# A change to a kernel

A Trainium2 kernel in raw Bass. Each change is traced through the code before it is run; then its result is given, and at the end why.

## The inputs

From the reference program:

~~~python
D_MODEL = 2048
BATCH = 1
SEQ = 512
DEPTH = 1
DEC_BATCH = 8
DEC_SEQ = 1
PAST_LEN = 256
PAGE_SIZE = 128
H_ATT = 8
DK_ATT = 64
DV_ATT = 128
H_RNN = 8
DK_RNN = 128
DV_RNN = 128
D_ATT = H_ATT * DV_ATT
D_RNN = H_RNN * DV_RNN
D_MIX = D_ATT + D_RNN
QK_ATT_W = H_ATT * 2 * DK_ATT
RNN_K_W = H_RNN * DK_RNN
IN_WIDTHS = (QK_ATT_W, QK_ATT_W, D_ATT, RNN_K_W, RNN_K_W, D_RNN, D_RNN)
D_IN = QK_ATT_W * 2 + D_ATT + RNN_K_W * 2 + D_RNN * 2
D_FF = 5632
CONV_W = 3
D_PLE = 256
ROPE_THETA = 10000.0
EPS = 1e-6
Q_BLOCK = 128
RNN_CHUNK = 16
NEG_INF = -1e30
kernel_name = "hymba_diffattn_hgrn2_convffn_step"
~~~

The reference program's inputs, by name, type and shape:

~~~text
x_prompt: float32 [1, 512, 2048]
x_sample: float32 [8, 1, 2048]
p_prompt: float32 [1, 1, 512, 256]
p_sample: float32 [1, 8, 1, 256]
cache_k: float32 [1, 20, 128, 8, 128]
cache_v: float32 [1, 20, 128, 8, 128]
state_rnn: float32 [1, 8, 8, 128, 128]
state_ffn_conv: float32 [1, 8, 2, 5632]
page_table: int32 [8, 2]
norm_mix: float32 [1, 2048]
w_in: float32 [1, 2048, 7168]
q_norm: float32 [1, 64]
k_norm: float32 [1, 64]
lam_q1: float32 [1, 64]
lam_k1: float32 [1, 64]
lam_q2: float32 [1, 64]
lam_k2: float32 [1, 64]
att_out_norm: float32 [1, 128]
rnn_out_norm: float32 [1, 128]
lower_bounds: float32 [2, 1024]
w_out: float32 [1, 2048, 2048]
norm_ffn: float32 [1, 2048]
w_gate: float32 [1, 2048, 5632]
w_up: float32 [1, 2048, 5632]
conv_w: float32 [1, 3, 5632]
conv_b: float32 [1, 5632]
w_down: float32 [1, 5632, 2048]
norm_ple: float32 [1, 2048]
w_ple_gate: float32 [1, 2048, 2048]
w_ple_proj: float32 [1, 256, 2048]
~~~

## The kernel

This version passes the check below. Parts that the changes do not touch are left out, as marked.

~~~python
from contextlib import ExitStack
import numpy as np
import concourse.bass as bass
from concourse import mybir
F32 = mybir.dt.float32
F32R = mybir.dt.float32r
I32 = mybir.dt.int32
ALU = mybir.AluOpType
ACT = mybir.ActivationFunctionType
AX = mybir.AxisListType
P = 128
D = 2048
SEQ = 512
NS = 8
T = SEQ + NS
# ... lines 16 to 19 left out
HEADS = 8
DK = 64
PAGE = 128
PAGES = 2
NPG = NS * PAGES
# ... lines 25 to 31 left out
SUB = 32
SUBS = P // SUB
# ... lines 34 to 50 left out
C_RNN = C_OUT + KT
C_FFN = C_OUT + OUT_CHUNKS
# ... lines 53 to 77 stand in the diff
    def place(self, names):
        names = list(names) + (["pad"] if len(names) % 2 else [])
# ... lines 80 to 82 left out
        self.padded = names[-1] == "pad"
    def close(self, times):
        self.base = [b + times * self.per for b in self.start]
    def last(self, it):
        return 1, it * self.per + self.start[1]
# ... lines 88 to 94 left out
    def task(self, name, it=0):
        b, i = self.at[name]
        return b, it * self.per + (self.start[b] + i + 1)
ROWS_A = {"norm_mix": 0, "norm_ffn": 16, "norm_ple": 32, "lb0": 48, "lb1": 56, "q": 64, "k": 65, "att": 66, "rnn": 67}
# ... lines 99 to 117 left out
def constants():
# ... lines 119 to 124 left out
    swap = np.zeros((P, P), np.float32)
# ... lines 126 to 144 left out
    pad = np.zeros((P, NS, NS, 2), np.float32)
# ... lines 146 to 156 left out
def program(nc, a, o):
    ctx = ExitStack()
    early, heads, late = ExitStack(), ExitStack(), ExitStack()
# ... lines 160 to 174 left out
    sq_sum = sb("sq_sum", [P, T])
    sqx = sb("sqx", [P, 2, T])
    pad_out = sb("pad_out", [32, 1])
    def K(name):
        at, w = _K[name]
        return const[:, at:at + w] if at < NKEPT else tables[:, at - NKEPT:at - NKEPT + w]
    def vec(row, n=1):
        return vecs[:, row:row + n]
# ... lines 183 to 194 left out
    score = hb("score", [P, 2, SEQ])
    wgt = hb("wgt", [P, SEQ])
    wT = hb("wT", [P, 10, P])
    k_pages = hb("k_pages", [P, NPG, P])
    k_nat = hb("k_nat", [P, 5, P])
    v_nat = hb("v_nat", [P, 5, P])
    coef = hb("coef", [16, 1])
    lb = hb("lb", [P, HEADS])
    oml = hb("oml", [P, HEADS])
    lbt = hb("lbt", [P, 3, HEADS])
    gain_a = hb("gain_a", [P, 1])
# ... lines 206 to 213 stand in the diff
    row_sum = hb("row_sum", [P, 2])
    row_inv = hb("row_inv", [P, 2])
# ... lines 216 to 220 left out
    w_sum = hb("w_sum", [P, NPG])
# ... lines 222 to 226 left out
    oT = hb("oT", [P, T])
    mix_a = hb("mix_a", [P, T])
    mix_r = hb("mix_r", [P, T])
    r_o = hb("r_o", [P, T])
    r_g = r_o
    z_f = hb("z_f", [P, T])
    z_i = hb("z_i", [P, T])
    z_r = hb("z_r", [P, T])
    z_g = hb("z_g", [P, T])
    r_k = hb("r_k", [P, T])
# ... lines 237 to 240 left out
    r_qm = hb("r_qm", [P, SEQ])
# ... lines 242 to 246 left out
    i_nat = hb("i_nat", [P, 5, P])
    ks_nat = hb("ks_nat", [NS, P])
    kh_nat = hb("kh_nat", [P, 4, P])
    intra = hb("intra", [P, 4, P])
    state = hb("state", [P, BLOCKS_T, P])
    s_state = hb("s_state", [P, NS, P])
# ... lines 253 to 290 left out
    full = [sem(f"scratch{i}_full") for i in range(2)]
    free = [sem(f"scratch{i}_free") for i in range(2)]
    S = {}
    def flag(name):
        if name not in S:
            S[name] = sem(name)
        return S[name]
    def two(ap):
        return ap.rearrange("p (a b) -> p a b", a=2)
    def flat(ap):
        return ap.rearrange("p a b -> p (a b)")
    def m_wide(b):
        return M[b][:, :, 0:TH]
# ... lines 304 to 307 left out
    scratch = Scratch()
# ... lines 309 to 318 left out
        scratch.base = [0, 0]
# ... lines 320 to 322 left out
        for plan, (h0, h1) in zip(plans, spans):
# ... lines 324 to 339 left out
    def evacuated(name, h):
        blk = BLOCKS.index(name)
        g = blk % 2
        return g_sum[g], h * PER_HEAD[g] + (blk // 2 + 1)
    def read(name, it):
        b, v = scratch.task(name, it)
        return free[b], v
    block = ctx.enter_context(nc.Block())
    @block.sync
    def _(sp):
# ... lines 350 to 362 left out
        def setup():
# ... lines 364 to 385 left out
            for n, name in enumerate(("lam_q1", "lam_k1", "lam_q2", "lam_k2")):
                sp.dma_start(lamv[:, n, :], a[name].to_broadcast([P, DK])).then_inc(flag("lam_in"), 16)
# ... lines 388 to 402 left out
        def step(plan, it, h, r, pages):
            attention = any("ssq_q" in x for x in plan)
            recurrence = any("ssq_r" in x for x in plan)
            for s in range(HALVES):
                if attention and (not isinstance(h, int) or s >= 2 * EARLY_CHUNKS):
                    weights(h, s)
                if not attention and s % 2 == 0:
                    j = s // 2
                    if j >= 2:
                        load(C_OUT + j, j % 2, w_out, 0, KC, j * P)
                    if j == 2:
                        for k in range(HEADS - 1):
# ... lines 415 to 427 stand in the diff
                if attention and s == 18:
                    b, v = scratch.task("pages1", it)
                    sp.wait_ge(full[b], v)
# ... lines 431 to 440 stand in the diff
                setup()
                for n in range(NPG):
                    pages.append(sp.value_load(pages_sb[0:1, n:n + 1], min_val=0, max_val=a["cache_k"].shape[1] - 1))
            elif what == "heads":
                plan, h0, h1 = arg
                if h0 == 0:
                    step(plan, 0, 0, None, pages)
                elif h1 == HEADS:
# ... lines 449 to 454 left out
                    sp.wait_ge(flag("mix_a_out"), (HEADS - 1) * 16)
# ... lines 456 to 468 left out
            elif what == "out":
# ... lines 470 to 474 left out
                sp.wait_ge(flag("s_state_out"), HEADS * 16)
# ... lines 476 to 502 left out
            elif what == "ple":
                with sp.Fori(0, KT // 2) as m:
                    for j in range(6):
# ... lines 506 to 508 left out
                        else:
                            n = KT - 2 * GATE_TILES
                            load(c, j % 2, w_pg, 2 * GATE_TILES, n, col)
                            sp.dma_start(w_raw[:, j % 2, n:GATE_TILES, :], w_pp[:, :, bass.ds(col, P)]).then_inc(w_landed[j % 2], 16)
# ... lines 513 to 517 left out
    def _(pe):
# ... lines 519 to 523 left out
        def task(name, it, waits=(), counts=(), reads=()):
            b, v = scratch.task(name, it)
            if not isinstance(v, int) or v >= 2:
                pe.wait_ge(free[b], v - 1)
            others = [scratch.at[x][1] for x in reads if scratch.at[x][0] != b]
            if others:
                last = [x for x in reads if scratch.at[x] == (1 - b, max(others))][0]
                pe.wait_ge(*read(last, it))
            for f, n in waits:
                pe.wait_ge(flag(f), n)
            for sem_, n in counts:
                pe.wait_ge(sem_, n)
            return b
# ... lines 537 to 540 left out
        def wide(name, it, waits, lhsT, rhs):
            wide_into(task(name, it, waits), lhsT, rhs)
# ... lines 543 to 546 left out
        def small(name, it, h, r):
            n = None if h is None else h + 1
            m = None if r is None else r + 1
# ... lines 550 to 560 stand in the diff
                for y in range(8):
                    mm = turn(M[b][:, y // 4, (y % 4) * P:(y % 4 + 1) * P], k_pages[:, i * 8 + y, :], P)
                mm.then_inc(full[b], 1)
            elif name in ("v_nat", "k_nat", "i_nat"):
                if name == "v_nat":
                    b = task(name, it, [], [evacuated("v", h)])
# ... lines 567 to 608 left out
            elif name == "s_turn":
                b = task(name, it, [], (), ["s_out"])
                turn(M[b][:, 0, 0:NS], s_o[:, :], NS).then_inc(full[b], 1)
            elif name == "att_out":
                b = task(name, it, [], (), ["w2", "w3", "v_nat"])
                for i in range(4):
                    for j in range(i + 1):
# ... lines 616 to 622 stand in the diff
                    mm = turn(M[b][:, 0, j * P:(j + 1) * P], r_kh[:, j * P:(j + 1) * P], P)
                mm.then_inc(full[b], 1)
            elif name == "intra":
                b = task(name, it, [("r_km_done", m), ("r_qm_done", m)])
                for j in range(BLOCKS_T):
                    for i in range(SUBS):
# ... lines 629 to 656 left out
        def pad(it):
            if scratch.padded:
                b = task("pad", it)
                pe.matmul(M[b][0:32, 0, 0:64], ident[:, 0:32], ident[:, 0:64], start=True, stop=True).then_inc(full[b], 1)
        def step(plan, it, h, r):
            for s in range(HALVES):
                if h is not None:
                    j = s // 2
                    c = h * HEAD_CHUNKS + j
                    blk, g = j // 2, (j // 2) % 2
                    if s % 2 == 0:
                        split_ready(c)
                    if s % 4 == 0:
                        product_free(g, h * PER_HEAD[g] + blk // 2)
                    mm = part(g, j % 2, (s % 2) * 4, (s % 4) * 4, 4, s % 4 == 0, s % 4 == 3, act2,
                              ("act_lo_ready", (s % 4) * 4 + 1) if r is None and s < 4 else None)
                    if s % 2 == 1:
                        mm.then_inc(w_used, 1)
                if h is None:
                    n = s // 2
                    if s % 2 == 0:
                        split_ready(C_OUT + n)
                        product_free(n % 2, g_out[n % 2] + n // 2)
                    mm = part(n % 2, n % 2, (s % 2) * 4, (s % 2) * 4, 4, s % 2 == 0, s % 2 == 1, act2,
                              ("act_lo_ready", KT + 1 + (s % 2) * 4) if n == 0 else None)
                    if s % 2 == 1:
                        mm.then_inc(w_used, 1)
                if r is None and s == 4:
                    sum_of_squares(SUM_EARLY)
                    pe.wait_ge(flag("tables_in"), 16)
                for name in plan[s]:
                    small(name, it, h, r)
            pad(it)
# ... lines 690 to 694 left out
        def part(g, slot, j0, k0, n, first, last, x, wait_k=None, wait_last=None):
            return passes(G[g], slot, j0, k0, n, first, last, x, wait_k, wait_last)
        def passes(out, slot, j0, k0, n, first, last, x, wait_k=None, wait_last=None):
# ... lines 698 to 726 left out
        def visit(what, arg):
# ... lines 728 to 750 left out
            elif what == "heads":
                plan, h0, h1 = arg
# ... lines 753 to 844 left out
    def _(act):
# ... lines 846 to 850 left out
        def take(name, it, waits=()):
            b, v = scratch.task(name, it)
            act.wait_ge(full[b], v)
            for f, n in waits:
                act.wait_ge(flag(f), n)
# ... lines 856 to 886 stand in the diff
                func(kT[:, i * 4:(i + 1) * 4, 0:PAST], pages_view(b), ACT.Copy).then_inc(free[b], 1)
            elif name in ("k_nat", "v_nat"):
                dst, outs = (k_nat, ("k_prompt", "k_sample")) if name == "k_nat" else (v_nat, ("v_prompt", "v_sample"))
                b = take(name, it)
                if not isinstance(h, int):
                    act.wait_ge(flag(f"{name}_out"), h * 32)
                act.activation(dst[:, 0:4, :], M[b][:, 0, :].rearrange("p (j d) -> p j d", j=4), ACT.Copy)
                act.activation(dst[0:NS, 4, :], M[b][0:NS, 1, 0:P], ACT.Copy).then_inc(free[b], 1)
                act.wait_ge(free[b], scratch.task(name, it)[1])
                pr = o[outs[0]][0, 0].rearrange("g t h d -> t g h d")[:, :, bass.ds(h, 1), :].rearrange("t g h d -> t g (h d)")
                act.dma_start(pr, dst[:, 0:4, :]).then_inc(flag(f"{name}_out"), 16)
                sa = o[outs[1]][0, :, 0, bass.ds(h, 1), :].rearrange("b h d -> b (h d)")
                act.dma_start(sa, dst[0:NS, 4, :]).then_inc(flag(f"{name}_out"), 16)
# ... lines 900 to 907 left out
            elif name.startswith("late_score"):
# ... lines 909 to 911 left out
                func(score[:, 1, 0:w], score[:, 1, 0:w], ACT.Copy, scale=row_lam[:, 0:1]).then_inc(flag("second_done"), 1)
# ... lines 913 to 923 left out
            elif name == "s_turn":
                b = take(name, it)
                func(oT[:, SEQ:T], M[b][:, 0, 0:NS], ACT.Copy).then_inc(free[b], 1)
            elif name == "att_out":
                b = take(name, it)
                func(oT[:, 0:SEQ], M[b][:, 0, :], ACT.Copy).then_inc(free[b], 1)
# ... lines 930 to 936 stand in the diff
                func(i_nat[0:NS, 4, :], M[b][0:NS, 1, 0:P], ACT.Copy)
                func(ks_nat[:, :], M[b][0:NS, 1, P:2 * P], ACT.Copy).then_inc(free[b], 1)
            elif name == "kh_nat":
                b = take(name, it)
                func(kh_nat[:, :, :], M[b][:, 0, :].rearrange("p (j d) -> p j d", j=4), ACT.Copy).then_inc(free[b], 1)
            elif name == "rnn":
                b = take(name, it)
                func(r_o[:, 0:SEQ], M[b][:, 0, :], ACT.Copy).then_inc(free[b], 1)
            elif name == "s_rnn":
                b = take(name, it)
                func(r_o[:, SEQ:T], M[b][:, 0, 0:NS], ACT.Copy).then_inc(free[b], 1)
# ... lines 948 to 954 stand in the diff
            act.dma_start(mix_d[bass.ds(row, 1), :, :].rearrange("k p t -> p (k t)"), tile[:, :]).then_inc(flag(f"{name}_out"), 16)
        def mixed(k, src):
            func(act_hi[:, k, :], src, ACT.Copy).then_inc(flag("act_hi_ready"), 1)
        def mixed_back(k):
            act.wait_ge(flag(f"mix_in{k}"), 16)
            mixed(k, xT[:, k, :])
        def step(plan, it, h, r):
            for s in range(HALVES):
# ... lines 963 to 965 left out
                        mixed_back(k)
# ... lines 967 to 1001 stand in the diff
                if h is not None and s == 4:
                    act.wait_ge(*evacuated("q", h))
# ... lines 1004 to 1030 stand in the diff
        def squares(n, slot, src):
            if not isinstance(n, int) or n >= 2:
                act.wait_ge(flag("sq_sum_done"), n - 1)
            func(sqx[:, slot, :], src, ACT.Square).then_inc(flag("squares"), 1)
        def norm(b, v):
            act.wait_ge(full[b], v)
            func(two(R[:, :]), m_wide(b), ACT.Ln, scale=1.0 / D, bias=K("eps")).then_inc(free[b], 1)
            act.wait_ge(free[b], v)
            func(R[:, :], R[:, :], ACT.Exp, scale=-0.5).then_inc(flag("R_ready"), 1)
        def write_x(t0, t1, *tasks):
            for name in tasks:
                act.wait_ge(*read(name, 0))
            act.dma_start(xt_d.rearrange("k p t -> p k t")[:, :, t0:t1], xT0[:, :, t0:t1]).then_inc(flag("xT_written"), 16)
        norm_task = None
        def visit(what, arg):
            nonlocal norm_task
            if what == "early":
# ... lines 1048 to 1055 left out
                act.wait_ge(*read("rows_a", 0))
                act.wait_ge(*read("rows_b", 0))
# ... lines 1058 to 1074 left out
            elif what == "heads":
                plan, h0, h1 = arg
# ... lines 1077 to 1150 left out
            elif what == "ple":
# ... lines 1152 to 1165 left out
                def ple(m, x, before, last=False):
# ... lines 1167 to 1175 left out
                    func(gate[:, :], gate[:, :], ACT.Sigmoid).then_inc(flag("gate_done"), 1)
# ... lines 1177 to 1187 left out
    def _(dve):
# ... lines 1189 to 1192 left out
        def take(name, it, waits=()):
            b, v = scratch.task(name, it)
            dve.wait_ge(full[b], v)
            for f, n in waits:
                dve.wait_ge(flag(f), n)
            return b
        def scaled(g, z, n):
# ... lines 1200 to 1203 left out
            dve.tensor_tensor(z[:, 0:TA], z[:, 0:TA], low_part[:, :], ALU.add).then_inc(g_sum[g], 1)
        def added(g, x, n):
            dve.tensor_tensor(x, high_sums(G[g]), x, ALU.add).then_inc(g_low[g], 1)
            dve.wait_ge(g_low[g], n)
            dve.tensor_tensor(x[:, 0:TA], low_sums(G[g]), x[:, 0:TA], ALU.add).then_inc(g_free[g], 1)
        def evacuate(name, h, z):
            blk = BLOCKS.index(name)
            dve.wait_ge(w_used, h * HEAD_CHUNKS + 2 * blk + 2)
            scaled(blk % 2, z[:, :], h * PER_HEAD[blk % 2] + (blk // 2 + 1))
# ... lines 1213 to 1222 stand in the diff
                z, dst, i, sig = (z_q, q_rot, 1, "q_rot_done") if name == "rot_q" else (z_k, k_rot, 2, "k_rot_done")
                b = take(name, it)
                dve.tensor_tensor(two(rot[:, :]), m_wide(b), two(K("sin")), ALU.mult).then_inc(free[b], 1)
                dve.wait_ge(free[b], scratch.task(name, it)[1])
                dve.wait_ge(flag("cos_done"), h * 2 + i)
                dve.tensor_tensor(dst[:, :], z[:, :], rot[:, :], ALU.add).then_inc(flag(sig), 1)
                dve.wait_ge(flag(sig), n)
                if name == "rot_q":
                    dve.tensor_tensor(q_pad[:, :, :], q_rot[:, SEQ:T].unsqueeze(2).broadcast_to([P, NS, 16]),
                                      K("pad_q").rearrange("p (b c) -> p b c", b=NS), ALU.mult).then_inc(flag("q_pad_done"), 1)
                else:
                    dve.tensor_copy(kT[:, :, PAST:PAST + 1].rearrange("p b o -> p (b o)"), k_rot[:, SEQ:T]).then_inc(flag("kT_new_done"), 1)
            elif name == "v_nat":
                dve.wait_ge(*evacuated("v", h))
# ... lines 1237 to 1266 left out
            elif name == "s_score":
# ... lines 1268 to 1271 left out
                dve.wait_ge(*read(name, it))
# ... lines 1273 to 1278 left out
                dve.tensor_scalar(new_w[0:16, :], K("pairs")[0:16, :], s_p[:, PAST:PAST + 1], None, ALU.mult).then_inc(flag("new_w_done"), 1)
            elif name == "s_prob":
                b = take(name, it)
                dve.tensor_reduce(w_sum[:, :], M[b][:, 0, 0:32].rearrange("p (x w) -> p x w", w=2), AX.X, ALU.add).then_inc(flag("w_sum_done"), 1)
                dve.tensor_copy(new_v[0:16, :], M[b][0:16, 1, 0:P]).then_inc(free[b], 1)
                dve.wait_ge(flag("w_sum_done"), n)
                wp = w_pad[:, :, :].rearrange("p (b g) c -> p b g c", g=PAGES)
                for g in range(PAGES):
# ... lines 1287 to 1295 stand in the diff
                dve.wait_ge(free[b], scratch.task(name, it)[1])
                dve.tensor_tensor(intra[:, :, :], intra[:, :, :],
                                  K("pairs_in").unsqueeze(1).broadcast_to([P, BLOCKS_T, P]), ALU.mult).then_inc(flag("intra_done"), 1)
            elif name == "upd":
                b = take(name, it, [("exp_b", m)])
# ... lines 1301 to 1311 left out
                dve.wait_ge(*read("i_nat", it))
                dve.tensor_tensor(s_iexp[:, :, :], i_nat[0:NS, 4:5, :].broadcast_to([NS, NS, P]),
                                  K("delta_p")[0:NS, :].unsqueeze(2).broadcast_to([NS, NS, P]), ALU.mult).then_inc(flag("s_iexp_done"), 1)
            elif name == "s_upd":
                b = take(name, it, [("f_s_done", m), ("s_state_in", r * 16 + 16)])
                for y in range(NS):
# ... lines 1318 to 1327 stand in the diff
            for s in range(HALVES):
                if h is not None and s % 4 == 0 and s > 0:
                    name = BLOCKS[s // 4 - 1]
                    evacuate(name, h, {"q": z_q, "k": z_k, "v": z_v, "f": z_f, "i": z_i, "r": z_r}[name])
                if r is not None and s == 0:
                    evacuate("g", r, z_g)
                if h is None and s % 2 == 0 and s > 0:
                    out_sum(s // 2 - 1)
                if h is None and s == 0:
                    for k in range(4):
                        mixed(k, xT[:, k, :])
# ... lines 1339 to 1372 stand in the diff
                                      rs[:, :, MID:MID + 1].broadcast_to([P, SEQ // SUB, SUB]), ALU.subtract).then_inc(flag("b_mid"), 1)
                    for i in range(SUBS):
                        w, mid = (i + 1) * SUB, i * SUB + MID
# ... lines 1376 to 1386 stand in the diff
        def out_sum(n):
            dve.wait_ge(w_used, C_OUT + n + 1)
            dve.wait_ge(flag(f"x_back{n}"), 16)
            added(n % 2, xT[:, n, :], g_out[n % 2] + (n // 2 + 1))
        def operand(k, src, gain, n):
            dve.wait_ge(flag("act_hi_ready"), n)
            dve.scalar_tensor_tensor(act_lo[:, k, :], src, gain, act_hi[:, k, :].bitcast(F32), ALU.mult, ALU.subtract).then_inc(flag("act_lo_ready"), 1)
        def add_squares(n, slot):
# ... lines 1395 to 1397 left out
            dve.tensor_tensor(sq_sum[:, :], sq_sum[:, :], sqx[:, slot, :], ALU.add).then_inc(flag("sq_sum_done"), 1)
        def zero_sum(n):
            dve.memset(sq_sum[:, :], 0.0).then_inc(flag("sum_zeroed"), 1)
            dve.wait_ge(flag("sum_zeroed"), n)
        def pad(it):
            if scratch.padded:
                b = take("pad", it)
                dve.tensor_copy(pad_out[:, :], M[b][0:32, 0, 0:1]).then_inc(free[b], 1)
        def visit(what, arg):
            if what == "early":
# ... lines 1408 to 1411 left out
                dve.wait_ge(*read("rows_a", 0))
                dve.wait_ge(*read("rows_b", 0))
# ... lines 1414 to 1418 left out
                dve.wait_ge(*read("x31", 0))
# ... lines 1420 to 1456 left out
            elif what == "heads":
                plan, h0, h1 = arg
# ... lines 1459 to 1540 left out
            elif what == "ple":
                def ple(m, x, first=False, last=False):
# ... lines 1543 to 1559 left out
                    dve.tensor_tensor(gate[:, 0:TA], gate[:, 0:TA], low_part[:, :], ALU.add).then_inc(flag("pp_done"), 1)
# ... lines 1561 to 1564 left out
                    dve.tensor_tensor(y_t[:, x, :], column(xT, n), gate[:, :], ALU.add).then_inc(flag("y_done"), 1)
# ... lines 1566 to 1571 left out
                ple(KT // 2 - 1, 1, last=True)
        phases(visit)
# ... lines 1574 to 1594 stand in the diff
                for name in ("xs", "x31", "x30"):
                    pool.wait_ge(*read(name, 0))
                for i in range(POOL_TILES):
                    x = xT0[:, SUM_EARLY + i, :]
                    dst = sq_sum if i == 0 else sq_pool
                    if i > 0:
                        pool.wait_ge(flag("pool_sum"), 2 * i - 1)
                    nc.gpsimd.tensor_tensor(dst[:, :], x, x, ALU.mult).then_inc(flag("pool_sum"), 1)
                    if i > 0:
                        pool.wait_ge(flag("pool_sum"), 2 * i)
                        nc.gpsimd.tensor_tensor(sq_sum[:, :], sq_sum[:, :], sq_pool[:, :], ALU.add).then_inc(flag("pool_sum"), 1)
# ... lines 1606 to 1609 left out
                nc.gpsimd.memset(new_w[:, :], 0.0).then_inc(flag("zeros_set"), 1)
                nc.gpsimd.memset(new_v[:, :], 0.0).then_inc(flag("zeros_set"), 1)
# ... lines 1612 to 1623 stand in the diff
        "norm_mix", "w_in", "q_norm", "k_norm", "lam_q1", "lam_k1", "lam_q2", "lam_k2", "att_out_norm", "rnn_out_norm",
        "lower_bounds", "w_out", "norm_ffn", "w_gate", "w_up", "conv_w", "conv_b", "w_down", "norm_ple", "w_ple_gate",
# ... lines 1626 to 1652 left out
~~~

## The check

Each version is built for the chip and then run in the instruction-level simulator with its race detector on. The run must end, and the outputs must be finite and agree with the reference within bounds. A version can fail by a data race, a semaphore race, a deadlock, NaN or inf, wrong values, a read of memory that it has not written, or a refusal by the build. The simulator fills memory that was never written with NaN and refuses most reads of bytes that still belong to an earlier tile.

## Change 1, to the kernel above

~~~diff
--- before.py
+++ after.py
@@ -53,25 +53,27 @@
 C_PLE = C_FFN + GROUPS * GROUP_CHUNKS
 C_END = C_PLE + PLE_CHUNKS
 ATTENTION = {
-    6: ["ssq_q"], 8: ["rot_q"], 10: ["ssq_k"],
-    12: ["rot_k"], 13: ["pages0"], 14: ["pages1", "v_nat"], 15: ["k_nat", "score0"],
-    16: ["s_score"], 17: ["score1"], 18: ["w0"], 19: ["s_prob", "score2", "w1"],
-    21: ["score3"], 22: ["w2"], 24: ["w3", "s_out"], 25: ["s_turn", "att_out"], 27: ["ssq_a"],
+    10: ["ssq_q", "ssq_k"], 12: ["pages0"], 13: ["pages1", "rot_q"], 14: ["rot_k"], 15: ["v_nat", "k_nat"],
+    16: ["score0", "s_score"], 17: ["score1"], 18: ["w0"], 19: ["s_prob", "score2", "w1"],
+    21: ["score3"], 22: ["w2"], 24: ["w3", "s_out"], 25: ["s_turn"], 27: ["att_out"],
 }
 RECURRENCE = {
-    3: ["i_nat"], 7: ["kh_nat"], 9: ["upd"], 11: ["intra"], 14: ["rnn"], 16: ["s_upd"], 18: ["s_rnn"], 20: ["ssq_r"],
+    0: ["i_nat"], 1: ["kh_nat"], 2: ["upd"], 3: ["intra"], 5: ["rnn"], 7: ["s_upd"], 8: ["s_rnn"], 11: ["ssq_r", "ssq_a"],
+}
+RECURRENCE_ALONE = {
+    0: ["ssq_a", "i_nat", "kh_nat", "upd", "intra"], 3: ["rnn"], 5: ["s_upd"], 7: ["s_rnn"], 10: ["ssq_r"],
 }
 HALVES = 2 * HEAD_CHUNKS
-K_PAGES_AT = {True: {10: range(NPG)}, False: {6: range(0, 6), 8: range(6, 11), 10: range(11, NPG)}}
+K_PAGES_AT = {True: {10: range(NPG)}, False: {4: range(0, 6), 6: range(6, 11), 8: range(11, NPG)}}
 V_PAGES_AT = {18: range(0, 6), 20: range(6, 11), 22: range(11, NPG)}
 def tasks_of(attention, recurrence):
     plan = []
+    of_recurrence = RECURRENCE if attention else RECURRENCE_ALONE
     for s in range(HALVES):
-        plan.append((RECURRENCE.get(s, []) if recurrence else []) + (ATTENTION.get(s, []) if attention else []))
+        plan.append((of_recurrence.get(s, []) if recurrence else []) + (ATTENTION.get(s, []) if attention else []))
     return plan
 def late_parts(plan, s):
-    late = ["late_" + name for name in plan[s - 1] if name.startswith("score")] if s > 0 else []
-    return (["late_ssq_r"] if s > 1 and "ssq_r" in plan[s - 2] else []) + late
+    return ["late_" + name for name in plan[s - 1] if name.startswith("score")] if s > 0 else []
 class Scratch:
     def __init__(self):
         self.base = [0, 0]
@@ -206,8 +208,10 @@
     z_q = hb("z_q", [P, T])
     z_k = hb("z_k", [P, T])
     z_v = hb("z_v", [P, T])
-    sq, rot, zn = sqx[:, 0, :], sqx[:, 1, :], sq_sum
+    sq, rot = sqx[:, 0, :], sqx[:, 1, :]
+    sq_k = rot
     rr = hb("rr", [P, T])
+    zn_q, zn_k = rr, sq
     q_rot, k_rot = z_q, z_k
     row_max = hb("row_max", [P, 2])
     neg_max = hb("neg_max", [P, 2])
@@ -415,13 +419,14 @@
                             x_back(k)
                     if 4 <= j < 4 + HEADS - 1:
                         x_back(HEADS + j - 4)
-                if attention and s == (10 if r is None else 6):
+                if s == (10 if r is None else 4):
                     if r is None:
                         sp.wait_ge(flag("xT_written"), 16)
                         sp.wait_ge(flag("act_lo_ready"), KT)
                         sp.wait_ge(flag("sq_sum_done"), SUM_EARLY)
                     else:
-                        sp.wait_ge(flag("mix_a_done"), h)
+                        sp.wait_ge(flag("sq_a"), h)
+                        sp.dma_start(s_state[:, :, :], a["state_rnn"][0, :, bass.ds(r, 1), :, :].rearrange("b h k v -> k (b h) v")).then_inc(flag("s_state_in"), 16)
                 if attention and s in K_PAGES_AT[r is None]:
                     for n in K_PAGES_AT[r is None][s]:
                         sp.dma_start(k_pages[:, n, :], a["cache_k"][0, bass.ds(pages[n], 1), :, bass.ds(h, 1), :].rearrange("g t h d -> (g t) (h d)")).then_inc(flag("k_pages_in"), 16)
@@ -431,10 +436,6 @@
                 if attention and s in V_PAGES_AT:
                     for n in V_PAGES_AT[s]:
                         sp.dma_start(v_pages[:, n, :], a["cache_v"][0, bass.ds(pages[n], 1), :, bass.ds(h, 1), :].rearrange("g t h d -> (g t) (h d)")).then_inc(flag("v_pages_in"), 16)
-                if recurrence and s == 8:
-                    if not attention:
-                        sp.wait_ge(flag("mix_a_done"), HEADS)
-                    sp.dma_start(s_state[:, :, :], a["state_rnn"][0, :, bass.ds(r, 1), :, :].rearrange("b h k v -> k (b h) v")).then_inc(flag("s_state_in"), 16)
         pages = []
         def visit(what, arg):
             if what == "early":
@@ -550,11 +551,11 @@
             if name == "ssq_q":
                 wide(name, it, [("sq_q", n)], K("ones64"), sq)
             elif name == "rot_q":
-                wide(name, it, [("zn_done", h * 2 + 1)], K("swap"), zn)
+                wide(name, it, [("zn_done", h * 2 + 1)], K("swap"), zn_q)
             elif name == "ssq_k":
-                wide(name, it, [("sq_k", n)], K("ones64"), sq)
+                wide(name, it, [("sq_k", n)], K("ones64"), sq_k)
             elif name == "rot_k":
-                wide(name, it, [("zn_done", h * 2 + 2)], K("swap"), zn)
+                wide(name, it, [("zn_done", h * 2 + 2)], K("swap"), zn_k)
             elif name in ("pages0", "pages1"):
                 i = int(name[-1])
                 b = task(name, it, [("k_pages_in", h * (NPG * 16) + NPG * 16)])
@@ -616,7 +617,7 @@
                         mm = pe.matmul(M[b][:, 0, i * P:(i + 1) * P], v_nat[:, j, :], wT[:, i * (i + 1) // 2 + j, :], start=j == 0, stop=j == i)
                 mm.then_inc(full[b], 1)
             elif name == "ssq_a":
-                wide(name, it, [("sq_a", n)], K("ones"), sq)
+                wide(name, it, [("sq_a", m)], K("ones"), mix_a)
             elif name == "kh_nat":
                 b = task(name, it, [("r_kh_done", m)])
                 for j in range(4):
@@ -856,31 +857,24 @@
             return b
         def func(out, in_, f, **kw):
             return act.activation(out, in_, f, **kw)
+        SUMS = {"ssq_q": (rr, DK, "rr_q"), "ssq_k": (sq, DK, "rr_k"), "ssq_a": (mix_a, P, "rr_a"), "ssq_r": (mix_r, P, "rr_r")}
+        def log_sum(name, it):
+            dst, count, _ = SUMS[name]
+            b = take(name, it)
+            func(two(dst[:, :]), m_wide(b), ACT.Ln, scale=1.0 / count, bias=K("eps")).then_inc(free[b], 1)
+        def inv_root(name, it):
+            dst, _, sig = SUMS[name]
+            act.wait_ge(*read(name, it))
+            func(dst[:, :], dst[:, :], ACT.Exp, scale=-0.5).then_inc(flag(sig), 1)
         def small(name, it, h, r):
             n = None if h is None else h + 1
             m = None if r is None else r + 1
-            if name in ("ssq_q", "ssq_k", "ssq_a", "ssq_r"):
-                if name == "ssq_a":
-                    b, v = scratch.last(it)
-                    act.wait_ge(full[b], v)
-                else:
-                    b, v = take(name, it), scratch.task(name, it)[1]
-                count = DK if name in ("ssq_q", "ssq_k") else P
-                if name == "ssq_k":
-                    act.wait_ge(flag("zn_done"), h * 2 + 1)
-                elif name == "ssq_r":
-                    if h is not None:
-                        act.wait_ge(flag("zn_done"), h * 2 + 2)
-                elif name == "ssq_a":
-                    act.wait_ge(*evacuated("r", h))
-                elif name == "ssq_q":
-                    if h is not None and not isinstance(h, int):
-                        act.wait_ge(flag("mix_a_done"), h)
-                ln = func(two(rr[:, :]), m_wide(b), ACT.Ln, scale=1.0 / count, bias=K("eps"))
-                ln.then_inc(free[b], 1)
-                act.wait_ge(free[b], v)
-                sig = {"ssq_q": "rr_q", "ssq_k": "rr_k", "ssq_a": "rr_a", "ssq_r": "rr_r"}[name]
-                func(rr[:, :], rr[:, :], ACT.Exp, scale=-0.5).then_inc(flag(sig), 1)
+            if name in ("ssq_q", "ssq_k"):
+                log_sum(name, it)
+            elif name in ("ssq_a", "ssq_r"):
+                if h is None:
+                    log_sum(name, it)
+                    inv_root(name, it)
             elif name in ("pages0", "pages1"):
                 i = int(name[-1])
                 b = take(name, it)
@@ -930,7 +924,9 @@
                 act.wait_ge(free[b], scratch.task(name, it)[1])
                 sb_, sv = scratch.task("s_turn", it)
                 act.wait_ge(free[sb_], sv)
-                func(sq[:, :], oT[:, :], ACT.Square).then_inc(flag("sq_a"), 1)
+                if r is not None:
+                    act.wait_ge(flag("mix_a_out"), r * 16 + 16)
+                func(mix_a[:, :], oT[:, :], ACT.Square).then_inc(flag("sq_a"), 1)
             elif name == "i_nat":
                 b = take(name, it)
                 func(i_nat[:, 0:4, :], M[b][:, 0, :].rearrange("p (j d) -> p j d", j=4), ACT.Copy).then_inc(flag("i_nat_done"), 1)
@@ -948,7 +944,6 @@
                 act.wait_ge(free[b], scratch.task(name, it)[1])
                 b3, v3 = scratch.task("rnn", it)
                 act.wait_ge(free[b3], v3)
-                act.wait_ge(flag("s_state_out"), r * 16 + 16)
                 func(mix_r[:, :], r_o[:, :], ACT.Square).then_inc(flag("sq_r"), 1)
         def write_mix(name, h, tile, row):
             act.wait_ge(flag(f"{name}_done"), h + 1)
@@ -967,35 +962,34 @@
                 if s % 2 == 0 and (r is not None or s >= 2 * EARLY_CHUNKS - 2):
                     j = s // 2 + 1
                     split((HEADS if h is None else h) * HEAD_CHUNKS + j, (HEADS if h is None else h) * len(BLOCKS) + j // 2, j % 2)
-                if r is not None and s == 0:
-                    small("ssq_a", it, r, None)
                 for name in late_parts(plan, s):
                     small(name, it, h, r)
                 if h is None and s == 0:
                     for k in range(4, HEADS - 1):
                         mixed_back(k)
-                    act.wait_ge(flag("mix_a_done"), HEADS)
-                    mixed(HEADS - 1, mix_a[:, :])
                 if h is None and s % 2 == 0 and 2 <= s < 2 * HEADS:
                     mixed_back(HEADS + s // 2 - 1)
                 if h is None and s == 24:
                     act.wait_ge(flag("mix_r_done"), HEADS)
                     mixed(KT - 1, mix_r[:, :])
-                if r is not None and s == 0:
-                    act.wait_ge(*evacuated("f", r))
+                if h is not None and s == 17:
+                    act.wait_ge(*evacuated("f", h))
                     func(r_k[:, :], z_f[:, :], ACT.Sigmoid, scale=-1.0)
                     func(z_f[:, :], z_f[:, :], ACT.Sigmoid).then_inc(flag("sig_f"), 1)
+                if r is not None and s == (17 if h is not None else 12):
+                    act.wait_ge(flag("r_normed"), r + 1)
                     act.wait_ge(*evacuated("g", r))
-                    func(r_g[:, :], z_g[:, :], ACT.Sigmoid).then_inc(flag("sig_g"), 1)
-                    act.wait_ge(flag("f_done"), r + 1)
+                    func(mix_r[:, :], z_g[:, :], ACT.Sigmoid).then_inc(flag("sig_g"), 1)
+                if h is not None and s == 17:
+                    act.wait_ge(flag("f_done"), h + 1)
                     func(r_kh[:, :], z_f[:, 0:SEQ], ACT.Ln).then_inc(flag("log_f"), 1)
-                if r is not None and s == 2:
-                    act.wait_ge(flag("b_left"), r + 1)
+                if h is not None and s == 18:
+                    act.wait_ge(flag("b_left"), h + 1)
                     func(r_kh[:, :], r_kh[:, :], ACT.Exp).then_inc(flag("exp_left"), 1)
-                    act.wait_ge(flag("b_mid"), r + 1)
+                    act.wait_ge(flag("b_mid"), h + 1)
                     func(r_qm[:, :], r_qm[:, :], ACT.Exp).then_inc(flag("exp_mid"), 1)
-                if r is not None and s == 4:
-                    act.wait_ge(flag("mid_b"), r * SUBS + SUBS)
+                if h is not None and s == 20:
+                    act.wait_ge(flag("mid_b"), h * SUBS + SUBS)
                     for i in range(SUBS):
                         func(r_km(i), r_km(i), ACT.Exp).then_inc(flag("exp_km"), 1)
                     func(r_e[:, :], r_b[:, :], ACT.Exp).then_inc(flag("exp_b"), 1)
@@ -1004,27 +998,36 @@
                     func(sq[:, :], z_q[:, :], ACT.Square).then_inc(flag("sq_q"), 1)
                 if h is not None and s == 8:
                     act.wait_ge(*evacuated("k", h))
-                    func(sq[:, :], z_k[:, :], ACT.Square).then_inc(flag("sq_k"), 1)
-                if h is not None and s == 10:
+                    func(sq_k[:, :], z_k[:, :], ACT.Square).then_inc(flag("sq_k"), 1)
+                if h is not None and s == 12:
+                    beside = ["ssq_r", "ssq_a"] if r is not None else []
+                    for name in beside:
+                        log_sum(name, it)
+                    for name in ["ssq_q", "ssq_k"] + beside:
+                        inv_root(name, it)
+                if h is not None and s == 14:
                     act.wait_ge(flag("q_rot_done"), h + 1)
                     for m_ in range(2):
                         e = func(q_map[:, m_, :], q_rot[:, 0:SEQ], ACT.Copy, scale=K("maps")[:, m_:m_ + 1])
                     e.then_inc(flag("q_map_done"), 1)
                 for name in plan[s]:
-                    if name != "ssq_a":
-                        small(name, it, h, r)
-                if r is not None and s == 13:
+                    small(name, it, h, r)
+                if h is None and s == 0:
+                    act.wait_ge(flag("mix_a_done"), HEADS)
+                    mixed(HEADS - 1, mix_a[:, :])
+                if r is not None and s == 4:
                     act.wait_ge(*read("upd", it))
                     act.dma_start(o["rnn_prompt"][0, 0, bass.ds(r, 1), :, :].rearrange("h k v -> k (h v)"), state[:, BLOCKS_T - 1, :]).then_inc(flag("state_out"), 16)
-                if r is not None and s == 17:
+                if r is not None and s == 9:
                     act.wait_ge(*read("s_upd", it))
                     act.dma_start(o["rnn_sample"][0, :, bass.ds(r, 1), :, :].rearrange("b h k v -> k (b h) v"), s_state[:, :, :]).then_inc(flag("s_state_out"), 16)
                 if r is not None and s == 23 and h is not None:
                     write_mix("mix_r", r, mix_r, r + HEADS)
-                if r is not None and s == 3 and h is not None:
+                if r is not None and s == 14 and h is not None:
                     write_mix("mix_a", r, mix_a, r)
+                if r is not None and s == 20:
+                    act.wait_ge(flag("s_state_out"), r * 16 + 16)
             if r is not None and h is not None:
-                act.wait_ge(flag("mix_a_out"), r * 16 + 16)
                 act.wait_ge(flag("mix_r_out"), r * 16 + 16)
         def operand(k, src, gain):
             func(act_hi[:, k, :], src, ACT.Copy, scale=gain).then_inc(flag("act_hi_ready"), 1)
@@ -1213,10 +1216,10 @@
         def small(name, it, h, r):
             n = None if h is None else h + 1
             m = None if r is None else r + 1
-            if name in ("ssq_q", "ssq_k"):
-                z, gain, i = (z_q, ROWS_A["q"], 1) if name == "ssq_q" else (z_k, ROWS_A["k"], 2)
+            if name in ("norm_q", "norm_k"):
+                z, zn, gain, i = (z_q, zn_q, ROWS_A["q"], 1) if name == "norm_q" else (z_k, zn_k, ROWS_A["k"], 2)
                 dve.wait_ge(flag("rr_q" if i == 1 else "rr_k"), n)
-                dve.scalar_tensor_tensor(zn[:, :], z[:, :], vec(gain), rr[:, :], ALU.mult, ALU.mult).then_inc(flag("zn_done"), 1)
+                dve.scalar_tensor_tensor(zn[:, :], z[:, :], vec(gain), zn[:, :], ALU.mult, ALU.mult).then_inc(flag("zn_done"), 1)
                 dve.wait_ge(flag("zn_done"), h * 2 + i)
                 dve.tensor_tensor(z[:, :], zn[:, :], K("cos"), ALU.mult).then_inc(flag("cos_done"), 1)
             elif name in ("rot_q", "rot_k"):
@@ -1287,9 +1290,9 @@
                     t = dve.tensor_tensor(wp[:, :, g, :], w_sum[:, g * NS:(g + 1) * NS].unsqueeze(2).broadcast_to([P, NS, NS]),
                                           K("delta8").rearrange("p (b c) -> p b c", b=NS), ALU.mult)
                 t.then_inc(flag("w_pad_done"), 1)
-            elif name == "ssq_a":
-                dve.wait_ge(flag("rr_a"), n)
-                dve.scalar_tensor_tensor(mix_a[:, :], oT[:, :], gain_a[:, 0:1], rr[:, :], ALU.mult, ALU.mult).then_inc(flag("mix_a_done"), 1)
+            elif name == "norm_a":
+                dve.wait_ge(flag("rr_a"), m)
+                dve.scalar_tensor_tensor(mix_a[:, :], oT[:, :], gain_a[:, 0:1], mix_a[:, :], ALU.mult, ALU.mult).then_inc(flag("mix_a_done"), 1)
             elif name == "intra":
                 b = take(name, it)
                 dve.tensor_scalar(flat(intra[:, :, :]), M[b][:, 0, :], FINITE, -FINITE, ALU.min, ALU.max).then_inc(free[b], 1)
@@ -1318,10 +1321,12 @@
                     t = dve.scalar_tensor_tensor(s_state[:, y, :], s_state[:, y, :], f_s[:, y:y + 1],
                                                  M[b][:, y // 4, (y % 4) * P:(y % 4 + 1) * P], ALU.mult, ALU.add)
                 t.then_inc(free[b], 1)
-            elif name == "late_ssq_r":
+            elif name == "norm_r":
                 dve.wait_ge(flag("rr_r"), m)
-                dve.scalar_tensor_tensor(r_o[:, :], r_o[:, :], vec(ROWS_A["rnn"]), rr[:, :], ALU.mult, ALU.mult).then_inc(flag("r_normed"), 1)
-                dve.wait_ge(flag("r_normed"), m)
+                dve.scalar_tensor_tensor(r_o[:, :], r_o[:, :], vec(ROWS_A["rnn"]), mix_r[:, :], ALU.mult, ALU.mult).then_inc(flag("r_normed"), 1)
+            elif name == "gate_r":
+                dve.wait_ge(flag("sig_g"), m)
+                dve.tensor_tensor(z_g[:, :], z_g[:, :], mix_r[:, :], ALU.mult).then_inc(flag("r_gate"), 1)
                 dve.wait_ge(flag("r_gate"), m)
                 dve.tensor_tensor(mix_r[:, :], r_o[:, :], z_g[:, :], ALU.mult).then_inc(flag("mix_r_done"), 1)
         def step(plan, it, h, r):
@@ -1339,34 +1344,31 @@
                 if s % 2 == 0 and (r is not None or s >= 2 * EARLY_CHUNKS - 2):
                     j = s // 2 + 1
                     low((HEADS if h is None else h) * HEAD_CHUNKS + j, j % 2)
-                if r is not None and s == 0:
-                    small("ssq_a", it, r, None)
                 for name in late_parts(plan, s):
                     small(name, it, h, r)
                 if h is None and s == 0:
                     for k in range(4, HEADS - 1):
                         mixed(k, xT[:, k, :])
+                    small("norm_a", it, h, r)
                     mixed(HEADS - 1, mix_a[:, :])
                 if h is None and s % 2 == 0 and 2 <= s < 2 * HEADS:
                     k = HEADS + s // 2 - 1
                     mixed(k, xT[:, k, :])
                 if h is None and s == 24:
                     mixed(KT - 1, mix_r[:, :])
-                if r is not None and s == 0:
-                    dve.wait_ge(flag("sig_f"), r + 1)
-                    dve.tensor_scalar(z_f[:, :], z_f[:, :], oml[:, bass.ds(r, 1)], lb[:, bass.ds(r, 1)], ALU.mult, ALU.add).then_inc(flag("f_done"), 1)
-                    dve.wait_ge(flag("f_done"), r + 1)
+                if h is not None and s == 17:
+                    dve.wait_ge(flag("sig_f"), h + 1)
+                    dve.tensor_scalar(z_f[:, :], z_f[:, :], oml[:, bass.ds(h, 1)], lb[:, bass.ds(h, 1)], ALU.mult, ALU.add).then_inc(flag("f_done"), 1)
+                    dve.wait_ge(flag("f_done"), h + 1)
                     dve.tensor_copy(f_s[:, :], z_f[:, SEQ:T]).then_inc(flag("f_s_done"), 1)
-                    dve.tensor_scalar(r_k[:, :], r_k[:, :], oml[:, bass.ds(r, 1)], None, ALU.mult).then_inc(flag("r_k_done"), 1)
-                    dve.wait_ge(flag("sig_g"), r + 1)
-                    dve.tensor_tensor(z_g[:, :], z_g[:, :], r_g[:, :], ALU.mult).then_inc(flag("r_gate"), 1)
-                    dve.wait_ge(flag("log_f"), r + 1)
+                    dve.tensor_scalar(r_k[:, :], r_k[:, :], oml[:, bass.ds(h, 1)], None, ALU.mult).then_inc(flag("r_k_done"), 1)
+                    dve.wait_ge(flag("log_f"), h + 1)
                     dve.tensor_tensor_scan(r_b[:, :], K("restart"), r_kh[:, :], 0.0, ALU.mult, ALU.add).then_inc(flag("scan_done"), 1)
-                    dve.wait_ge(flag("scan_done"), r + 1)
+                    dve.wait_ge(flag("scan_done"), h + 1)
                     rb = r_b[:, :].rearrange("p (c t) -> p c t", t=P)
                     dve.tensor_tensor(r_kh[:, :].rearrange("p (c t) -> p c t", t=P),
                                       rb[:, :, P - 1:P].broadcast_to([P, BLOCKS_T, P]), rb, ALU.subtract).then_inc(flag("b_left"), 1)
-                if r is not None and s == 2:
+                if h is not None and s == 18:
                     rb = r_b[:, :].rearrange("p (c t) -> p c t", t=P)
                     rs = r_b[:, :].rearrange("p (c t) -> p c t", t=SUB)
                     dve.tensor_tensor(r_qm[:, :].rearrange("p (c t) -> p c t", t=SUB), rs,
@@ -1376,11 +1378,20 @@
                         dve.tensor_tensor(r_km(i), rb[:, :, mid:mid + 1].broadcast_to([P, BLOCKS_T, w]), rb[:, :, 0:w],
                                           ALU.subtract).then_inc(flag("mid_b"), 1)
                 for name in plan[s]:
-                    if name != "ssq_a":
-                        small(name, it, h, r)
+                    small(name, it, h, r)
+                if h is not None and s == 12:
+                    small("norm_q", it, h, r)
+                    small("norm_k", it, h, r)
+                if r is not None and s == (12 if h is not None else 10):
+                    small("norm_r", it, h, r)
+                if r is not None and h is not None and s == 12:
+                    small("norm_a", it, h, r)
+                if r is not None and s == (18 if h is not None else 12):
+                    small("gate_r", it, h, r)
             if r is not None and h is not None:
                 dve.wait_ge(flag("state_out"), r * 16 + 16)
                 dve.wait_ge(flag("mix_r_out"), r * 16 + 16)
+            pad(it)
         def mixed(k, src):
             dve.wait_ge(flag("act_hi_ready"), KT + k + 1)
             dve.tensor_tensor(act_lo[:, k, :], src, act_hi[:, k, :].bitcast(F32), ALU.subtract).then_inc(flag("act_lo_ready"), 1)
@@ -1574,21 +1585,22 @@
     @block.gpsimd
     def _(pool):
         def step(plan, it, h, r):
-            if r is None:
+            if h is None:
                 return
-            pool.wait_ge(flag("exp_left"), r + 1)
-            pool.wait_ge(flag("r_k_done"), r + 1)
+            pool.wait_ge(flag("exp_left"), h + 1)
+            pool.wait_ge(flag("r_k_done"), h + 1)
             nc.gpsimd.tensor_tensor(r_kh[:, :], r_k[:, 0:SEQ], r_kh[:, :], ALU.mult).then_inc(flag("r_kh_done"), 1)
-            pool.wait_ge(flag("exp_mid"), r + 1)
-            nc.gpsimd.tensor_tensor(r_qm[:, :], z_r[:, 0:SEQ], r_qm[:, :], ALU.mult).then_inc(flag("r_qm_done"), 1)
             rk = r_k[:, 0:SEQ].rearrange("p (c t) -> p c t", t=P)
             for i in range(SUBS):
                 w = (i + 1) * SUB
-                pool.wait_ge(flag("exp_km"), r * SUBS + (i + 1))
+                pool.wait_ge(flag("exp_km"), h * SUBS + (i + 1))
                 t = nc.gpsimd.tensor_tensor(r_km(i), r_km(i), rk[:, :, 0:w], ALU.mult)
             t.then_inc(flag("r_km_done"), 1)
-            pool.wait_ge(flag("exp_b"), r + 1)
-            pool.wait_ge(flag("r_qm_done"), r + 1)
+            pool.wait_ge(flag("exp_mid"), h + 1)
+            pool.wait_ge(flag("exp_b"), h + 1)
+            pool.wait_ge(*evacuated("r", h))
+            nc.gpsimd.tensor_tensor(r_qm[:, :], z_r[:, 0:SEQ], r_qm[:, :], ALU.mult).then_inc(flag("r_qm_done"), 1)
+            pool.wait_ge(flag("r_qm_done"), h + 1)
             nc.gpsimd.tensor_tensor(r_qd, z_r[:, 0:SEQ], r_e[:, :], ALU.mult).then_inc(flag("r_qd_done"), 1)
         def visit(what, arg):
             if what == "early":
@@ -1612,12 +1624,10 @@
             elif what == "heads":
                 plan, h0, h1 = arg
                 if h0 == 0:
-                    return
-                if h1 == HEADS:
+                    step(plan, 0, 0, None)
+                elif h1 == HEADS:
                     with pool.Fori(h0, h1) as h:
                         step(plan, h - 1, h, h - 1)
-                else:
-                    step(plan, 0, None, HEADS - 1)
         phases(visit)
     ctx.close()
 _INS = ["x_prompt", "x_sample", "p_prompt", "p_sample", "cache_k", "cache_v", "state_rnn", "state_ffn_conv", "page_table",
~~~

### Trace

1. The diff, hunk by hunk.
   - Plans: ATTENTION loses "ssq_a" and is reordered. RECURRENCE moves to s=0..11 and gains "ssq_a". A separate RECURRENCE_ALONE appears, and `late_ssq_r` goes away.
   - Aliases: `sq_k = rot`, `zn_q, zn_k = rr, sq`.
   - SP: the wait at s=4 becomes `sq_a >= h`, and the `s_state` load moves there. k_pages load at s=4, 6, 8.
   - PE: operands zn_q, zn_k, sq_k, and `mix_a` for ssq_a.
   - ACT: `log_sum`/`inv_root`; att_out squares into `mix_a`; the gate chain moves to s=17, 18, 20 of head h; sig_g goes into `mix_r`; DMA stores and waits move.
   - DVE: norm_q/k/a/r, gate_r, the moved gate chain, and `pad(it)`.
   - Pool: the work is keyed on h instead of r, r_qm comes last, and it waits on `evacuated("r", h)`.

2. Task counts. ATTENTION holds ssq_q, ssq_k, pages0, pages1, rot_q, rot_k, v_nat, k_nat, score0-3, s_score, w0-3, s_prob, s_out, s_turn, att_out = 21. RECURRENCE holds 9, and so does the alone plan. The first phase is 21 plus a pad = 22, the loop 30 with no pad, the last 9 plus a pad = 10. Before, the counts were 22, 30 and 8, so `padded` was false and the DVE step needed no pad. PE calls `pad(it)` at its step's end, and DVE now does too. In phase one the pad is index 21 on bank 1 and PE waits for index 19's free. DVE takes it and increments free[1] once. The printed old step had no such call, so the new one is the matching consumer.

3. q/k norms. ACT squares z_q into sq at s=4 and z_k into slot 1 at s=8. PE runs ssq_q then ssq_k at s=10. Could log_sum("ssq_k") overwrite sq while ssq_q reads it? It first waits for ssq_k's full. The skill page "TensorE: Matmul & The Clock Gate" says matmuls complete in program order, so ssq_q is finished. DVE writes rot only in rot_q, after norm_k's `rr_k` wait, so PE is done with sq_k.
   norm_q turns rr into zn in place. PE rot_q waits `zn_done` h*2+1 and rot_k h*2+2, and DVE issues q before k. rr has no other writer left in the heads. For h=0, slot 1 held early squares, but `evacuated("k", 0)` comes after DVE's scaled evacuation, which needs R and hence the finished sum.

4. ssq_r and ssq_a in the loop. PE issues them at s=11. ACT's small does nothing for them when h is set, and at s=12, before pages0, it runs log_sum for both. PE's pages0 needs ssq_r's free, which that log_sum gives before ACT takes pages0. inv_root follows in order q, k, r, a, each after its own `read`. DVE at s=12 consumes rr_q, rr_k, rr_r, rr_a in that order. No cycle arises.

5. mix_a. Head 0: ACT writes the square at s=27, sq_a=1. In step h=1, PE waits sq_a>=1, ACT writes Ln then Exp, norm_a writes the result, and the store is issued at s=14 after mix_a_done. At s=27 ACT waits mix_a_out >= 16 before squaring head 1. Middle h=4, r=3: the wait is 64. At h=7, r=6 it is 112 = 7*16, matching SP's `(HEADS - 1) * 16`. oT is rewritten from s=25, after write_mix waited for mix_a_done, so norm_a's read is closed.

6. mix_r. s_rnn squares into it at s=8. norm_r reads the inverse root and increments r_normed; ACT's sigmoid into mix_r waits for that. gate_r waits sig_g, forms z_g, waits r_gate, then overwrites mix_r. The DVE read of the r_o that norm_r wrote has no direct r_normed wait, but sig_g was raised only after ACT waited for r_normed. The store at s=23 is waited for at step end, before the next square.

7. Gate chain at s=17..20. DVE evacuates f at s=16, after w_used h*14+8, given by PE s=15. ACT raises sig_f, DVE f_done, ACT log_f, DVE scan, b_left, then b_mid and mid_b at s=18. ACT takes exp_left and exp_mid at 18 and exp_km and exp_b at 20. Both engines place these after late_parts, so the order matches.
   WAR: r_k, r_kh, r_qm and r_km of head h-1 are last read by PE i_nat, kh_nat and intra at s=0, 1, 3. ACT has taken rnn (s=5) by s=17, and DVE has waited rr_r. r_e is rewritten at s=20, after ACT's read of upd and its take of rnn. f_s is read by DVE s_upd at s=7, and DVE's rr_r wait stands between that read and the copy at s=17.
   Whether r_km, r_e or r_qd are views of other buffers such as wT stands in omitted lines. So does the place where lb and oml are filled, which head 0 now needs one step earlier.

8. Pool. Phase 0 runs head 0, the loop heads 1 to 7, the last phase none: 8 in all. exp_km waits are 1..4, then h*4+1..h*4+4, up to 32. The z_r read waits for `evacuated("r", h)`, given by DVE at s=24. The next z_r evacuation follows DVE's rr_r, which needed rnn and so the Pool products. The GPSIMD warning about cores reading each other's partitions does not bite: the operations are lane-wise, and r_qd follows a wait on r_qm_done.

9. s_state. Loading head r=h-1 at s=4 overwrites head h-2's values. Its store is waited for by ACT at s=20 (r*16+16) before sq_a at s=27, so `sq_a >= h` covers it. Load h=1 needs only sq_a=1. k_pages' reader pages1 at s=13 is covered too. For DVE's s_upd at s=7, SP's s=4 wait depends only on the previous step, so no cycle forms.
   In the last phase the wait uses SP's `h`. If SP were passed None there, the build would object. SP tests `attention` rather than `h is None`, which suggests a number, but the call is omitted.

10. Last phase, s=0. PE runs ssq_a, i_nat, kh_nat, upd, intra. DVE evacuates g, handles mixed 0..6, then norm_a on rr_a=8, then waits for act_hi_ready KT+8. ACT runs small(ssq_a), i_nat and kh_nat, none of which wait on DVE's plan[0], then waits mix_a_done 8 and gives mixed(7). Could PE stall before its s=0 tasks? Its s=0 part needs only k 0..3; k 4..7 come at s=1. rnn at s=3 needs upd from DVE plan[0], reached after mixed(7). The norm_r (s=10), sigmoid (s=12), gate_r (s=12) and mix_r_done (s=24) order holds.

11. Scores. The only swap is s_score before late_score0; the task order score0, s_score, score1, w0 stays. pages0/1 at s=12/13 and rot_k at s=14 precede s_score. q_map at s=14 follows q_rot from s=13, and precedes score0. No cycle is visible.

12. Weighing. No printed line yields a fault. The riskiest new access is the in-place reuse of mix_a for squares, root and result. It is closed by `act.wait_ge(flag("mix_a_out"), r * 16 + 16)` together with the full wait in log_sum. What remains open is unseen: aliases of the r_ buffers, the filling of lb/oml and SP's last h. The forecast is a pass.

Verdict before the run: it passes the check (chance of passing: 71 in 100).

### Result

The version passed the check. It also gave the right result on a Trainium2 chip.

## Why change 1 passed

A near version deadlocked:

~~~text
DeadlockException: Deadlock detected!
simulate(): machine quiescent with 7 timeline(s) still parked — deadlock:
  Core 0: ACT waits for PE, PE waits for ACT.
  The program has branches, so an instruction said to be still to come may never run.
  Core 0: ACT is stuck at I-5057 (Activation, kernel.py:859): scratch1_full (Sem112) is 17 and must be >= 18. PE I-1891 (Matmult, kernel.py:541) would add 1, but comes 4 instructions after I-1887, where PE is stuck; 28 more instructions would add to it.
[cut]
~~~

From that version to this one:

~~~diff
--- before.py
+++ after.py
@@ -1392,4 +1392,5 @@
                 dve.wait_ge(flag("state_out"), r * 16 + 16)
                 dve.wait_ge(flag("mix_r_out"), r * 16 + 16)
+            pad(it)
         def mixed(k, src):
             dve.wait_ge(flag("act_hi_ready"), KT + k + 1)
~~~

The easiest place to break was the parity of the scratch tasks. The new `ATTENTION` holds 21 names. `place` appends `["pad"]` when `len(names) % 2`, so the plan becomes 22 and `scratch.padded` is true. PE's step ends in `pad(it)`, whose matmul adds to `full[b]`, and PE's next task on that bank waits `pe.wait_ge(free[b], v - 1)`. Only DVE's `pad` adds the matching `free[b]`, through `dve.tensor_copy(pad_out[:, :], ...)`. The old counts of 22, 30 and 8 needed no pad; the new ones are 22, 30 and 10 with pads in the first and last phases.

The near version differs only by lacking `pad(it)` at the end of the DVE step. Its message has ACT stuck with scratch1_full at 17 and needing 18, and PE stuck at I-1887, 4 instructions before I-1891. The pad is the 22nd name, so it falls on bank 1. Likely PE is held on free[1], short by the pad's missing increment, at the first bank-1 task after the first phase; the message does not print PE's semaphore. The deciding rule comes from the code: every full that PE raises needs one consumer that raises free. The simulator and the chip run both gave the right result.

The trace in hindsight. The forecast was right. Step 2 decided it: it counted 21, 30 and 9, found the pad on bank 1, and matched PE's `pad(it)` with DVE's. Step 12 nevertheless named `mix_a` as riskiest rather than the pad. Two statements are false. Step 3 says "DVE writes rot only in rot_q"; the `rot_k` branch writes `rot[:, :]` too, also after the `rr_k` wait, so the conclusion stands. Step 1 says of Pool that "r_qm comes last"; it moves behind the `r_km` products, but the `r_qd` product still follows it, as step 8 has it. Step 8's claim that rnn needs the Pool products, and the doubts of steps 7 and 9 on aliases, `lb`/`oml` and SP's last `h`, rested on left-out lines. The pass shows no fault there in the run made.

To carry over. When a schedule change alters the number of tasks in a two-bank plan, recount the parity of each phase. Check that any padding task PE now issues has a consumer that raises its free semaphore.
